# A change to a kernel

A Trainium2 kernel in Tile. Each change is traced through the code before it is run; then its result is given, and at the end why.

## The inputs

From the reference program:

~~~python
D_MODEL = 2048
BATCH = 1
SEQ = 256
DEPTH = 1
N_MIXERS = 3
N_HEADS = 16
HEAD_DIM = D_MODEL // N_HEADS
D_FF = 4 * D_MODEL
CONV_WIDTH = 31
MOBA_BLOCK = 256
MOBA_TOPK = 3
MOBA_Q_CHUNK = 16
FOX_Q_BLOCK = 128
NORM_EPS = 1e-6
NEG_INF = -1e30
LAYER_MIXERS = tuple(i % N_MIXERS for i in range(DEPTH))
N_CONV = LAYER_MIXERS.count(0)
N_MOBA = LAYER_MIXERS.count(1)
N_FOX = LAYER_MIXERS.count(2)
HEAD_DIM_2 = 128
N_HEADS_A = D_MODEL // 256
N_KV_A = max(1, N_HEADS_A // 4)
N_HEADS_B = D_MODEL // 256
GRID_W = 64
NA_ROWS = 8
NA_COLS = 16
Q_BLOCK = 128
ROPE_THETA = 10000.0
ROPE_AXIS_DIM = HEAD_DIM_2 // 2
D_FF_2 = -(-(8 * D_MODEL) // (3 * 256)) * 256
IN_SPLITS = (
    N_HEADS_A * HEAD_DIM_2,
    N_KV_A * HEAD_DIM_2,
    N_KV_A * HEAD_DIM_2,
    N_HEADS_B * HEAD_DIM_2,
    N_HEADS_B * HEAD_DIM_2,
    N_HEADS_B * HEAD_DIM_2,
    D_MODEL,
    D_MODEL,
)
D_IN = sum(IN_SPLITS)
_drawn_inputs = setup_inputs
def setup_inputs(seed=0):
    out = dict(first_inputs(seed))
    for name, value in second_inputs(seed + 1).items():
        if name != "x":
            out[name + "_2"] = value
    return out
def setup_inputs(seed=0):
    import zlib
    import numpy as np
    out = dict(_drawn_inputs(seed))
    spreads = {}
    factors = {'norm1_g': 4.596,
     'norm2_g': 3.33,
     'conv_b_in': 4.764,
     'conv_ln_g': 4.229,
     'conv_ln_b': 4.739,
     'conv_b_out': 2.927,
     'b_ada_2': 5.749,
     'norm1_w_2': 8.0,
     'q_norm_w_2': 8.0,
     'k_norm_w_2': 8.0,
     'nat_rpb_2': 51.242,
     'norm2_w_2': 6.909,
     'conv_dw_b': 3.667}
    for name, (base, spread) in spreads.items():
        noise = np.random.default_rng([zlib.crc32(name.encode()), seed]).standard_normal(out[name].shape)
        drawn = base * np.exp(spread * noise) if base else spread * noise
        out[name] = jnp.asarray(drawn.astype(out[name].dtype))
    for name, factor in factors.items():
        out[name] = (out[name] * factor).astype(out[name].dtype)
    return out
~~~

## The kernel

This version passes the check below.

~~~python
import math
from contextlib import ExitStack
import numpy as np
import concourse.bass as bass
import concourse.tile as tile
from concourse import mybir
F32 = mybir.dt.float32
F32R = mybir.dt.float32r
AF = mybir.ActivationFunctionType
ALU = mybir.AluOpType
AX = mybir.AxisListType
P = 128
D = 2048
KB = D // P
S = 256
HD = 128
GRID_W = 64
NA_ROWS = 8
NA_COLS = 16
CONV_W = 31
D_FF = 8192
D_FF2 = 5632
EPS = 1e-6
SCALE = HD ** -0.5
FF_GROUPS = (16, 14, 14)
AHEAD = 1
CONV_PACE = 1.1
QKV_ORDER = [8, 9, 10, 11, *range(8)] + [b + i for i in range(8) for b in (12, 20, 28)]
_VEC = [
    ("c", 16), ("c_2", 16), ("norm1_g", 16), ("norm2_g", 16), ("mod_b", 96),
    ("conv_b_in", 32), ("conv_dw_b", 16), ("conv_ln_g", 16), ("conv_ln_b", 16),
    ("conv_b_out", 16), ("norm1_w_2", 16), ("norm2_w_2", 16), ("b_ada_2", 96),
    ("final_w_2", 16), ("q_norm_w_2", 1), ("k_norm_w_2", 1), ("conv_dw_w", 16 * CONV_W),
]
VOFF = {}
_o = 0
for _n, _w in _VEC:
    VOFF[_n] = _o
    _o += _w
NVEC = _o
C_COS, C_SIN, C_ROT, C_FLIP, C_ID, C_MASK, NCONST = 0, 256, 512, 640, 768, 896, 960
class Builder:
    def __init__(self, ctx, tc, a):
        self.tc, self.nc, self.a = tc, tc.nc, a
        pool = lambda n, b, **k: ctx.enter_context(tc.tile_pool(name=n, bufs=b, **k))
        self.big = pool("big", 1)
        self.wp = pool("wp", 4)
        self.sp = pool("sp", 4)
        self.tp = pool("tp", 8)
        self.ps = pool("ps", 5, space=bass.MemoryType.PSUM)
        self.n = 0
        self.jobs = []
        self.rate = self.due = 0.0
        self.stages = []
        self.plan, self.ahead = self.weights(), []
    def nm(self, s):
        self.n += 1
        return f"{s}_{self.n}"
    def t1(self, w=S):
        return self.tp.tile([P, w], F32, tag="t1", name=self.nm("t1"))
    def t2(self):
        return self.tp.tile([P, 2, S], F32, tag="t2", bufs=2, name=self.nm("t2"))
    def small(self, w=16):
        return self.tp.tile([P, w], F32, tag="sm", bufs=4, name=self.nm("sm"))
    def keep(self, shape, name):
        return self.big.tile(shape, F32, tag=name, name=name)
    def mmps(self):
        return self.ps.tile([P, 2 * S], F32, tag="mm", name=self.nm("mm"))
    def aux(self):
        return self.ps.tile([P, 2 * S], F32, tag="aux", bufs=3, name=self.nm("aux"))
    def vec(self, name, i=0, n=1):
        o = VOFF[name] + i
        return self.vecs[:, o:o + n]
    def split(self, hi, lo, src):
        self.nc.scalar.copy(hi, src)
        self.nc.vector.tensor_tensor(out=lo, in0=src, in1=hi, op=ALU.subtract)
    def weights(self):
        a = self.a
        out = []
        for j in range(16):
            out += [(a["conv_in"][16 + j], 16, False), (a["conv_in"][j], 16)]
        out += [(a["conv_out"][j], 16) for j in range(16)]
        for g in range(4):
            out += [(a["w1"][g * 16 + j], 16) for j in range(16)]
            out += [(a["w2"][j][:, g * D:(g + 1) * D], 16) for j in range(16)]
        out += [(a["win"][b], 16) for b in QKV_ORDER]
        out += [(a["win"][b], 16) for b in (36, 52)]
        for j in range(16):
            if j < 15:
                out += [(a["win"][b + j + 1], 16) for b in (36, 52)]
            out.append((a["oab"][j], 16))
        out += [(a["wout"][j], 16) for j in range(16)]
        f0 = 0
        for n in FF_GROUPS:
            out += [((a["wg"] if j % 2 == 0 else a["wu"])[f0 + j // 2], 16) for j in range(2 * n)]
            out += [(a["wd"][j][:, f0 * P:(f0 + n) * P], n) for j in range(16)]
            f0 += n
        return out
    def take(self):
        while self.plan and len(self.ahead) <= AHEAD:
            self.ahead.append(self.load_w(*self.plan.pop(0)))
        return self.ahead.pop(0)
    def load_w(self, src, nk=16, parted=True):
        w = self.wp.tile([P, nk, P], F32, tag="wf", name=self.nm("wf"))
        self.nc.sync.dma_start(out=w, in_=src.rearrange("p (k c) -> p k c", c=P))
        if not parted:
            return w
        parts = []
        for k0 in range(0, nk, 8):
            n = min(8, nk - k0)
            wh = self.sp.tile([P, n, P], F32R, tag="wh", name=self.nm("wh"))
            wl = self.sp.tile([P, n, P], F32R, tag="wl", name=self.nm("wl"))
            self.split(wh, wl, w[:, k0:k0 + n, :])
            parts.append((wh, wl))
        return parts
    def mm(self, ps, w, k, x, first, last):
        wh, wl = w[k // 8]
        h, l = wh[:, k % 8, :], wl[:, k % 8, :]
        full = x.rearrange("p a t -> p (a t)")
        def main():
            self.nc.tensor.matmul(ps, lhsT=h, rhs=full, start=first, stop=last, skip_group_check=True)
        def corr():
            self.nc.tensor.matmul(ps[:, :S], lhsT=l, rhs=x[:, 0, :], start=False, stop=False, skip_group_check=True)
        if last:
            corr()
            main()
        else:
            main()
            corr()
    def mm_group(self, ws, x, ks, xs=None):
        xs = xs or ks
        pss = [self.mmps() for _ in ws]
        for i, (k, kx) in enumerate(zip(ks, xs)):
            for ps, w in zip(pss, ws):
                self.mm(ps, w, k, x[:, kx], i == 0, i == len(ks) - 1)
        return pss
    def linear(self, n, x, nk, evict, step=None, lead=3):
        j = 0
        while j < n:
            g = lead if j == 0 else 1
            g = min(g, n - j)
            ws = [self.take() for i in range(g)]
            pss = self.mm_group(ws, x, list(range(nk)))
            for i in range(g):
                evict(j + i, pss[i])
                if step:
                    step()
            j += g
    def total(self, ps, bias=None, out=None):
        nc = self.nc
        tb = self.t1()
        s = self.t1() if out is None else out
        if bias is None:
            nc.scalar.copy(tb, ps[:, S:])
        else:
            nc.scalar.activation(tb, ps[:, S:], AF.Identity, bias=bias)
        nc.vector.tensor_tensor(out=s, in0=ps[:, :S], in1=tb, op=ALU.add)
        return s
    def mod_part(self, src, part, cvec, bias, out):
        nc = self.nc
        H = D // 2
        red = self.small()
        for half in range(2):
            acc = self.wp.tile([P, H], F32, tag="acc", bufs=1, name=self.nm("acc"))
            c0 = part * D + half * H
            for k in range(0, KB, 2):
                w = self.wp.tile([P, 2, H], F32, tag="wf", name=self.nm("wm"))
                nc.sync.dma_start(out=w, in_=src[k * P:(k + 2) * P, c0:c0 + H].rearrange("(k p) c -> p k c", p=P))
                for i in range(2):
                    if k + i == 0:
                        nc.vector.tensor_scalar_mul(acc, w[:, 0], cvec[:, 0:1])
                    else:
                        nc.vector.scalar_tensor_tensor(out=acc, in0=w[:, i], scalar=cvec[:, k + i:k + i + 1], in1=acc,
                                                       op0=ALU.mult, op1=ALU.add)
                yield
            for g in range(2):
                tr = self.aux()
                for j in range(4):
                    nc.tensor.transpose(tr[:, j * P:(j + 1) * P], acc[:, (4 * g + j) * P:(4 * g + j + 1) * P],
                                        self.ident)
                nc.vector.tensor_reduce(out=red[:, 8 * half + 4 * g:8 * half + 4 * g + 4],
                                        in_=tr.rearrange("p (j k) -> p j k", k=P), op=ALU.add, axis=AX.X)
        nc.vector.tensor_add(out=out, in0=red, in1=bias)
        yield
    def mod_part_pe(self, src, part, cpad, bias, out):
        nc = self.nc
        row = self.aux()
        for k in range(KB):
            w = self.wp.tile([P, D], F32, tag="wf", name=self.nm("wm"))
            nc.sync.dma_start(out=w, in_=src[k * P:(k + 1) * P, part * D:(part + 1) * D])
            for j in range(4):
                nc.tensor.matmul(row[32 * j:32 * j + 32, :], lhsT=cpad[:, k], rhs=w[:, j * 512:(j + 1) * 512],
                                 start=(k == 0), stop=(k == KB - 1), skip_group_check=True)
            yield
        rows = self.t2().rearrange("p a t -> p (a t)")
        nc.scalar.copy(rows, row)
        tr = self.aux()
        for b in range(4):
            nc.tensor.transpose(tr[:, b * P:(b + 1) * P], rows[:, b * P:(b + 1) * P], self.ident)
        nc.vector.tensor_tensor(out=out.rearrange("p (j b) -> p j b", j=4),
                                in0=tr.rearrange("p (b j c) -> p j b c", b=4, j=4)[:, :, :, 0],
                                in1=bias.rearrange("p (j b) -> p j b", j=4), op=ALU.add)
        yield
    def run(self, gen):
        for _ in gen:
            pass
    def pace(self, rate):
        self.rate = rate
    def step(self, n=None):
        self.due += self.rate if n is None else n
        while self.due >= 1 and self.jobs:
            self.due -= 1
            while self.jobs:
                try:
                    next(self.jobs[0])
                    break
                except StopIteration:
                    self.jobs.pop(0)
        if not self.jobs:
            self.due = 0.0
    def flush(self):
        while self.jobs:
            self.step(1)
    def advance(self):
        for g in list(self.stages):
            try:
                next(g)
            except StopIteration:
                self.stages.remove(g)
    def rstd(self, ps, out=None):
        nc = self.nc
        v, y, t = self.t1(), self.t1(), self.t1()
        nc.scalar.activation(y, ps, AF.Sqrt, bias=self.eps)
        nc.vector.tensor_scalar_add(v, ps, EPS)
        nc.vector.reciprocal(y, y)
        nc.vector.tensor_tensor(out=t, in0=y, in1=y, op=ALU.mult)
        nc.vector.scalar_tensor_tensor(out=t, in0=t, scalar=-0.5, in1=v, op0=ALU.mult, op1=ALU.mult)
        r = self.t1() if out is None else out
        nc.vector.scalar_tensor_tensor(out=r, in0=t, scalar=1.5, in1=y, op0=ALU.add, op1=ALU.mult)
        return r
    def warm_sqrt(self, src):
        d = self.small(1)
        self.nc.scalar.activation(d, src, AF.Sqrt, scale=0.0, bias=self.eps)
    def sq_into(self, ps, src, first, last, ones=None):
        sq = self.t1()
        self.nc.scalar.activation(sq, src, AF.Square)
        self.nc.tensor.matmul(ps, lhsT=self.ones_d if ones is None else ones, rhs=sq, start=first, stop=last)
    def norm_to(self, dst, ps, a, b):
        nc = self.nc
        r = self.rstd(ps)
        for kb in range(KB):
            h = self.t1()
            nc.vector.tensor_tensor(out=h, in0=self.x[:, kb], in1=r, op=ALU.mult)
            h2 = self.t1()
            nc.scalar.activation(h2, h, AF.Identity, scale=a[:, kb:kb + 1], bias=b[:, kb:kb + 1])
            self.split(dst[:, kb, 0], dst[:, kb, 1], h2)
    def gain(self, name, sc, g):
        t = self.keep([P, 16], name)
        self.nc.vector.scalar_tensor_tensor(out=t, in0=sc, scalar=1.0, in1=g, op0=ALU.add, op1=ALU.mult)
        return t
    def actHL(self, tag):
        return self.big.tile([P, KB, 2, S], F32R, tag=tag, name=self.nm(tag))
    def head_norm_rope(self, q, w):
        nc = self.nc
        ps = self.aux()
        self.sq_into(ps[:, :S], q, True, True, ones=self.ones_h)
        r = self.rstd(ps[:, :S])
        nc.vector.scalar_tensor_tensor(out=q, in0=q, scalar=w, in1=r, op0=ALU.mult, op1=ALU.mult)
        yield
        yield
        rot = self.aux()
        nc.tensor.matmul(rot[:, :S], lhsT=self.rot, rhs=q, start=True, stop=True)
        ta, tb = self.t1(), self.t1()
        nc.vector.tensor_tensor(out=ta, in0=q, in1=self.cos, op=ALU.mult)
        nc.vector.tensor_tensor(out=tb, in0=rot[:, :S], in1=self.sin, op=ALU.mult)
        nc.vector.tensor_tensor(out=q, in0=ta, in1=tb, op=ALU.add)
    def tokens_first(self, v, out):
        nc = self.nc
        tr = self.aux()
        for kb in range(2):
            nc.tensor.transpose(tr[:, kb * P:(kb + 1) * P], v[:, kb * P:(kb + 1) * P], self.ident)
        nc.scalar.copy(out, tr[:, :S])
    def attend(self, q, k, v, dst, bias=None):
        nc = self.nc
        sc = self.aux()
        for b in range(2):
            nc.tensor.matmul(sc[:, b * S:(b + 1) * S], lhsT=q[:, b * P:(b + 1) * P], rhs=k,
                             start=(b == 0), stop=(b == 1), skip_group_check=True)
        p = self.t2()
        m, l = self.small(2), self.small(2)
        if bias is None:
            src = sc.rearrange("p (b k) -> p b k", b=2)
            scale = SCALE
        else:
            src = p
            scale = 1.0
            for b in range(2):
                nc.vector.scalar_tensor_tensor(out=p[:, b], in0=sc[:, b * S:(b + 1) * S], scalar=SCALE, in1=bias[b],
                                               op0=ALU.mult, op1=ALU.add)
        nc.vector.tensor_reduce(out=m, in_=src, op=ALU.max, axis=AX.X)
        nc.vector.tensor_scalar_mul(m, m, -scale)
        for b in range(2):
            nc.scalar.activation(p[:, b], src[:, b], AF.Exp, scale=scale, bias=m[:, b:b + 1],
                                 accum_out=l[:, b:b + 1])
        nc.vector.reciprocal(l, l)
        for b in range(2):
            nc.vector.tensor_scalar_mul(p[:, b], p[:, b], l[:, b:b + 1])
        yield
        yield
        tr = self.aux()
        for kb in range(2):
            for b in range(2):
                nc.tensor.transpose(tr[:, kb * S + b * P:kb * S + (b + 1) * P], p[:, b, kb * P:(kb + 1) * P], self.ident)
        pt = self.t2()
        nc.scalar.copy(pt.rearrange("p a t -> p (a t)"), tr)
        yield
        o = self.aux()
        for kb in range(2):
            nc.tensor.matmul(o[:, :S], lhsT=v[:, kb * P:(kb + 1) * P], rhs=pt[:, kb], start=(kb == 0), stop=(kb == 1))
        self.split(dst[:, 0], dst[:, 1], o[:, :S])
    def build(self):
        nc, a = self.nc, self.a
        vecs = self.vecs = self.keep([P, NVEC], "vecs")
        nc.sync.dma_start(out=vecs, in_=a["vecs"])
        const = self.keep([P, NCONST], "const")
        nc.sync.dma_start(out=const, in_=a["const"])
        self.cos, self.sin = const[:, C_COS:C_COS + S], const[:, C_SIN:C_SIN + S]
        self.rot, self.flip = const[:, C_ROT:C_ROT + P], const[:, C_FLIP:C_FLIP + P]
        self.ident = const[:, C_ID:C_ID + P]
        mask = const[:, C_MASK:C_MASK + GRID_W]
        self.ones_d = self.keep([P, P], "ones_d")
        nc.vector.memset(self.ones_d, 1.0 / D)
        self.eps = self.keep([P, 1], "eps")
        nc.vector.memset(self.eps, EPS)
        self.ones_h = self.keep([P, P], "ones_h")
        nc.vector.memset(self.ones_h, 1.0 / HD)
        x = self.x = self.keep([P, KB, S], "x")
        nc.sync.dma_start(out=x, in_=a["xT"].rearrange("p (k t) -> p k t", t=S))
        sc = self.keep([P, 32], "silu_c")
        nc.scalar.activation(sc, vecs[:, 0:32], AF.Silu)
        mods = self.keep([P, 192], "mods")
        mod = lambda b, i: mods[:, b * 96 + i * 16:b * 96 + (i + 1) * 16]
        co = self.big.tile([P, KB * S + KB * 32], F32, tag="m", name="co")
        cpad = co[:, KB * S:].rearrange("p (k c) -> p k c", c=32)
        co = co[:, :KB * S].rearrange("p (k t) -> p k t", t=S)
        nc.vector.memset(cpad, 0.0)
        nc.vector.tensor_copy(cpad[:, :, 0:1], sc[:, 0:16].unsqueeze(2))
        def mod_job_pe(i):
            return self.mod_part_pe(a["mod_w"], i, cpad, self.vec("mod_b", i * 16, 16), mod(0, i))
        def mod_job(b, i):
            return self.mod_part(a["mod_w"] if b == 0 else a["w_ada"], i, sc[:, b * 16:(b + 1) * 16],
                                 self.vec("mod_b" if b == 0 else "b_ada_2", i * 16, 16), mod(b, i))
        SH1, SC1, G1, SH2, SC2, G2 = range(6)
        st = self.aux()
        for kb in range(KB):
            self.sq_into(st[:, :S], x[:, kb], kb == 0, kb == KB - 1)
        xn = self.big.tile([P, KB, S], F32, tag="uHL", name="xn")
        r = self.rstd(st[:, :S])
        for kb in range(KB):
            nc.vector.tensor_tensor(out=xn[:, kb], in0=x[:, kb], in1=r, op=ALU.mult)
        self.run(mod_job_pe(SC1))
        self.run(mod_job_pe(SH1))
        a1 = self.gain("a1", mod(0, SC1), self.vec("norm1_g", 0, 16))
        h = self.actHL("hHL")
        for kb in range(KB):
            nc.scalar.activation(xn[:, kb], xn[:, kb], AF.Identity, scale=a1[:, kb:kb + 1],
                                 bias=mod(0, SH1)[:, kb:kb + 1])
            self.split(h[:, kb, 0], h[:, kb, 1], xn[:, kb])
        self.jobs = [mod_job_pe(G1), mod_job_pe(SC2), mod_job_pe(SH2)]
        self.pace(CONV_PACE)
        mean = self.aux()
        def conv_block(i, u):
            dst = co[:, i]
            w = lambda j: self.vec("conv_dw_w", i * CONV_W + j)
            nc.vector.tensor_scalar(out=dst, in0=u, scalar1=w(CONV_W - 1), scalar2=self.vec("conv_dw_b", i),
                                    op0=ALU.mult, op1=ALU.add)
            for j in range(CONV_W - 2, -1, -1):
                s = CONV_W - 1 - j
                nc.vector.scalar_tensor_tensor(out=dst[:, s:], in0=u[:, :S - s], scalar=w(j), in1=dst[:, s:],
                                               op0=ALU.mult, op1=ALU.add)
            nc.tensor.matmul(mean[:, :S], lhsT=self.ones_d, rhs=dst, start=(i == 0), stop=(i == KB - 1))
        for i in range(KB):
            w = self.take()
            ps = self.mmps()
            for k in range(KB):
                nc.tensor.matmul(ps[:, :S], lhsT=w[:, k], rhs=xn[:, k], start=(k == 0), stop=(k == KB - 1))
            sg = self.t1()
            nc.scalar.activation(sg, ps[:, :S], AF.Sigmoid, bias=self.vec("conv_b_in", i + 16))
            self.step()
            ps = self.mm_group([self.take()], h, list(range(KB)))[0]
            s = self.total(ps, bias=self.vec("conv_b_in", i))
            u = self.tp.tile([P, S], F32, tag="u", bufs=2, name=self.nm("u"))
            nc.vector.tensor_tensor(out=u, in0=s, in1=sg, op=ALU.mult)
            self.step()
            conv_block(i, u)
        self.warm_sqrt(sg[:, 0:1])
        mu = self.t1()
        nc.scalar.copy(mu, mean[:, :S])
        var = self.aux()
        for kb in range(KB):
            nc.vector.tensor_tensor(out=co[:, kb], in0=co[:, kb], in1=mu, op=ALU.subtract)
            self.sq_into(var[:, :S], co[:, kb], kb == 0, kb == KB - 1)
        r = self.rstd(var[:, :S])
        self.flush()
        s = self.actHL("uHL")
        for kb in range(KB):
            nc.vector.tensor_tensor(out=co[:, kb], in0=co[:, kb], in1=r, op=ALU.mult)
            t = self.t1()
            nc.scalar.activation(t, co[:, kb], AF.Silu, scale=self.vec("conv_ln_g", kb),
                                 bias=self.vec("conv_ln_b", kb))
            self.split(s[:, kb, 0], s[:, kb, 1], t)
        def residual(j, ps, g, bias=None, stat=None):
            t = self.total(ps, bias)
            nc.vector.scalar_tensor_tensor(out=x[:, j], in0=t, scalar=g[:, j:j + 1], in1=x[:, j],
                                           op0=ALU.mult, op1=ALU.add)
            if stat is not None:
                self.sq_into(stat, x[:, j], j == 0, j == KB - 1)
        g1 = self.keep([P, 16], "g1")
        nc.vector.tensor_scalar_add(g1, mod(0, G1), 1.0)
        st = self.aux()
        self.linear(16, s, KB,
                    lambda j, ps: residual(j, ps, g1, self.vec("conv_b_out", j), st[:, :S]))
        a2 = self.gain("a2", mod(0, SC2), self.vec("norm2_g", 0, 16))
        h = self.actHL("hHL")
        self.norm_to(h, st[:, :S], a2, mod(0, SH2))
        self.jobs = [mod_job(0, G2)] + [mod_job(1, i) for i in (SC1, SH1, G1)]
        self.pace(17 / 16)
        g2 = self.keep([P, 16], "g2")
        st = self.aux()
        for g in range(4):
            u = self.actHL("uHL")
            def ev_up(j, ps, u=u):
                t, r, v = self.total(ps), self.t1(), self.t1()
                nc.scalar.activation(r, t, AF.Relu)
                nc.scalar.activation(v, r, AF.Square)
                self.split(u[:, j, 0], u[:, j, 1], v)
            self.linear(16, h, KB, ev_up, step=self.step,
                        lead=3 if g == 0 else 1)
            if g == 0:
                self.pace(0.47)
                nc.vector.tensor_scalar_add(g2, mod(0, G2), 1.0)
            last = g == 3
            self.linear(16, u, KB,
                        lambda j, ps, last=last: residual(j, ps, g2, None, st[:, :S] if last else None),
                        step=self.step, lead=1)
        self.flush()
        a3 = self.gain("a3", mod(1, SC1), self.vec("norm1_w_2", 0, 16))
        h = self.actHL("hHL")
        self.norm_to(h, st[:, :S], a3, mod(1, SH1))
        NB = 8 * 6 * GRID_W
        att = self.big.tile([P, NB + 19 * S], F32, tag="m", name="att")
        bias = att[:, :NB].rearrange("p (h i c) -> p h i c", h=8, i=6)
        rows = att[:, NB:].rearrange("p (n t) -> p n t", t=S)
        kv, qg, vr = rows[:, 0:4], rows[:, 4:12], rows[:, 16:19]
        qk = rows[:, 12:16].rearrange("p (i n) t -> p i n t", n=2)
        rpb = a["rpb"]
        def build_bias():
            for hh in range(8):
                raw = self.t2().rearrange("p a t -> p (a t)")[:, :6 * GRID_W]
                for rl in range(2):
                    src = bass.AP(tensor=rpb.tensor, offset=(hh * 15 + 5 - rl) * 127, ap=[[1, 64], [127, 6], [1, 64]])
                    nc.sync.dma_start(out=raw[rl * 64:(rl + 1) * 64].rearrange("p (i c) -> p i c", i=6), in_=src)
                yield
                ps = self.aux()
                nc.tensor.matmul(ps[:, :6 * GRID_W], lhsT=self.flip, rhs=raw, start=True, stop=True)
                nc.vector.tensor_tensor(out=bias[:, hh], in0=ps[:, :6 * GRID_W].rearrange("p (i c) -> p i c", i=6),
                                        in1=mask.unsqueeze(1).to_broadcast([P, 6, GRID_W]), op=ALU.add)
        y = self.actHL("uHL")
        self.stages = [build_bias()]
        def value(t, out):
            self.tokens_first(t, out)
            yield
        def gqa(i):
            yield from self.attend(qg[:, i], kv[:, i // 4], kv[:, 2 + i // 4], y[:, i])
        def nat(t, i):
            v = vr[:, i % 3]
            self.tokens_first(t, v)
            bb = bias[:, i].rearrange("p i c -> p (i c)")
            yield from self.attend(qk[:, i % 2, 0], qk[:, i % 2, 1], v, y[:, 8 + i],
                                   bias=(bb[:, 2 * GRID_W:6 * GRID_W], bb[:, :4 * GRID_W]))
        def ev_qkv(j, ps):
            blk = QKV_ORDER[j]
            new = None
            if blk < 10:
                t = qg[:, blk] if blk < 8 else kv[:, blk - 8]
                self.total(ps, out=t)
                new = self.head_norm_rope(t, self.vec("q_norm_w_2" if blk < 8 else "k_norm_w_2"))
            elif blk < 12:
                new = value(self.total(ps), kv[:, blk - 8])
            elif blk < 28:
                n, i = (blk - 12) // 8, (blk - 12) % 8
                self.total(ps, out=qk[:, i % 2, n])
                if n:
                    new = gqa(i)
            else:
                new = nat(self.total(ps), blk - 28)
            self.advance()
            if new is not None:
                self.stages.append(new)
        self.jobs = [mod_job(1, SC2), mod_job(1, SH2)]
        self.pace(0.4)
        self.linear(len(QKV_ORDER), h, KB, ev_qkv, step=self.step)
        m = self.actHL("m")
        def gates(j):
            out = []
            for b in (36 + j, 52 + j):
                g = self.t1()
                nc.scalar.activation(g, self.total(self.mm_group([self.take()], h, list(range(16)))[0]),
                                     AF.Tanh, scale=0.5)
                out.append(g)
                self.advance()
            return out
        nxt = gates(0)
        for j in range(16):
            sa, sb = nxt
            if j < 15:
                nxt = gates(j + 1)
            while self.stages:
                self.advance()
            w = self.take()
            oa = self.total(self.mm_group([w], y, list(range(8)))[0])
            nc.vector.scalar_tensor_tensor(out=sa, in0=sa, scalar=1.0, in1=oa, op0=ALU.add, op1=ALU.mult)
            ob = self.total(self.mm_group([w], y, list(range(8, 16)))[0])
            nc.vector.scalar_tensor_tensor(out=sb, in0=sb, scalar=1.0, in1=ob, op0=ALU.add, op1=ALU.mult)
            nc.vector.tensor_tensor(out=sa, in0=sa, in1=sb, op=ALU.add)
            nc.scalar.mul(m[:, j, 0], sa, 0.5)
            nc.vector.scalar_tensor_tensor(out=m[:, j, 1], in0=sa, scalar=0.5, in1=m[:, j, 0],
                                           op0=ALU.mult, op1=ALU.subtract)
            self.step(1.2)
        self.flush()
        self.warm_sqrt(sb[:, 0:1])
        st = self.aux()
        self.linear(16, m, KB,
                    lambda j, ps: residual(j, ps, mod(1, G1), None, st[:, :S]), lead=1)
        a4 = self.gain("a4", mod(1, SC2), self.vec("norm2_w_2", 0, 16))
        h = self.actHL("hHL")
        self.norm_to(h, st[:, :S], a4, mod(1, SH2))
        self.jobs = [mod_job(1, G2)]
        self.pace(0.6)
        st = self.aux()
        f0 = 0
        for gi, n in enumerate(FF_GROUPS):
            u = self.actHL("uHL")
            tmp = {}
            def ev_ff(j, ps, u=u, tmp=tmp):
                t = self.total(ps)
                if j % 2 == 0:
                    g = self.t1()
                    nc.scalar.activation(g, t, AF.Silu)
                    tmp[j] = g
                else:
                    g = tmp.pop(j - 1)
                    v = self.t1()
                    nc.vector.tensor_tensor(out=v, in0=t, in1=g, op=ALU.mult)
                    self.split(u[:, j // 2, 0], u[:, j // 2, 1], v)
            self.linear(2 * n, h, KB, ev_ff,
                        step=self.step, lead=3 if gi == 0 else 1)
            last = gi == 2
            if last:
                self.warm_sqrt(u[:, n - 1, 0, 0:1])
            self.linear(16, u, n,
                        lambda j, ps, last=last: residual(j, ps, mod(1, G2), None, st[:, :S] if last else None),
                        lead=1)
            f0 += n
        r = self.rstd(st[:, :S])
        out = a["out"].rearrange("p (k t) -> p k t", t=S)
        for kb in range(KB):
            nc.vector.scalar_tensor_tensor(out=x[:, kb], in0=x[:, kb], scalar=self.vec("final_w_2", kb), in1=r,
                                           op0=ALU.mult, op1=ALU.mult)
            if kb % 4 == 3:
                nc.sync.dma_start(out=out[:, kb - 3:kb + 1], in_=x[:, kb - 3:kb + 1])
def _constants():
    f = np.float32
    t = np.arange(S)
    inv = (f(10000.0) ** (-np.arange(0, 64, 2, dtype=f) / f(64))).astype(f)
    ang = np.concatenate([(t // GRID_W).astype(f)[:, None] * inv, (t % GRID_W).astype(f)[:, None] * inv], axis=1)
    c = np.zeros((P, NCONST), f)
    c[:, C_COS:C_COS + S] = np.repeat(np.cos(ang).T, 2, axis=0)
    c[:, C_SIN:C_SIN + S] = np.repeat(np.sin(ang).T, 2, axis=0)
    for i in range(HD // 2):
        c[2 * i + 1, C_ROT + 2 * i] = -1.0
        c[2 * i, C_ROT + 2 * i + 1] = 1.0
    for r in range(2):
        for i in range(GRID_W):
            c[r * GRID_W + GRID_W - 1 - i, C_FLIP + r * GRID_W + i] = 1.0
    c[:, C_ID:C_ID + P] = np.eye(P, dtype=f)
    col = np.arange(P) % GRID_W
    cs = np.clip(col - NA_COLS // 2, 0, GRID_W - NA_COLS)[:, None]
    kc = np.arange(GRID_W)[None]
    c[:, C_MASK:C_MASK + GRID_W] = np.where((kc >= cs) & (kc < cs + NA_COLS), 0.0, -1e30)
    return c
def _blocks(w):
    k, n = w.shape
    return np.ascontiguousarray(w.reshape(k // P, P, n // P, P).transpose(2, 1, 0, 3)).reshape(n // P, P, k)
def _layout(i):
    i = {k: np.asarray(v) for k, v in i.items()}
    cols = []
    for name, w in _VEC:
        v = i[name]
        if name == "conv_dw_w":
            v = v[0].reshape(CONV_W, KB, P).transpose(2, 1, 0).reshape(P, -1)
        else:
            v = v.reshape(w, P).T
        cols.append(v)
    return {
        "vecs": np.ascontiguousarray(np.concatenate(cols, axis=1)),
        "const": _constants(),
        "xT": np.ascontiguousarray(i["x"][0].reshape(S, KB, P).transpose(2, 1, 0)).reshape(P, KB * S),
        "rpb": np.pad(i["nat_rpb_2"][0], ((0, 0), (0, 0), (48, 48))),
        "mod_w": np.ascontiguousarray(i["mod_w"][0]),
        "w_ada": np.ascontiguousarray(i["w_ada_2"][0]),
        "conv_in": _blocks(i["conv_w_in"][0]),
        "conv_out": _blocks(i["conv_w_out"][0]),
        "w1": _blocks(i["mlp_w1"][0]),
        "w2": _blocks(i["mlp_w2"][0]),
        "win": _blocks(i["w_in_2"][0]),
        "oab": np.concatenate([_blocks(i["w_oa_2"][0]), _blocks(i["w_ob_2"][0])], axis=2),
        "wout": _blocks(i["w_out_2"][0]),
        "wg": _blocks(i["w_ffn_gate_2"][0]),
        "wu": _blocks(i["w_ffn_up_2"][0]),
        "wd": _blocks(i["w_ffn_down_2"][0]),
    }
def kernel(**inputs):
    import concourse.bacc as bacc
    from concourse.bass_utils import run_bass_kernel_spmd
    arrays = _layout(inputs)
    nc = bacc.Bacc("TRN2", target_bir_lowering=False, num_devices=1)
    a = {}
    for name, arr in arrays.items():
        a[name] = nc.dram_tensor(f"in_{name}_dram", arr.shape, mybir.dt.from_np(arr.dtype), kind="ExternalInput").ap()
    a["out"] = nc.dram_tensor("out_0_dram", (P, KB * S), F32, kind="ExternalOutput").ap()
    with tile.TileContext(nc) as tc, ExitStack() as ctx:
        Builder(ctx, tc, a).build()
    r = run_bass_kernel_spmd(nc, [{f"in_{n}_dram": v for n, v in arrays.items()}], core_ids=[0])
    o = np.asarray(r.results[0]["out_0_dram"])
    return np.ascontiguousarray(o.reshape(P, KB, S).transpose(2, 1, 0)).reshape(1, S, D)
~~~

## The check

Each version is built for the chip and then run in the instruction-level simulator with its race detector on. The run must end, and the outputs must be finite and agree with the reference within bounds. A version can fail by a data race, a semaphore race, a deadlock, NaN or inf, wrong values, a read of memory that it has not written, or a refusal by the build. The simulator fills memory that was never written with NaN and refuses most reads of bytes that still belong to an earlier tile. Tile gives a tile its slot at its first write; tiles of one tag take their slots in the order in which the code first writes them, while other ready work may be reordered; a deadlock over slots is found when the kernel is built.

## Change 1, to the kernel above

~~~diff
--- before.py
+++ after.py
@@ -25,6 +25,9 @@
 FF_GROUPS = (16, 14, 14)
 AHEAD = 1
 CONV_PACE = 1.1
+NATIVE = tuple(range(16))
+PE_CONV = (14, 15)
+NDIAG = 28
 QKV_ORDER = [8, 9, 10, 11, *range(8)] + [b + i for i in range(8) for b in (12, 20, 28)]
 _VEC = [
     ("c", 16), ("c_2", 16), ("norm1_g", 16), ("norm2_g", 16), ("mod_b", 96),
@@ -52,6 +55,7 @@
         self.jobs = []
         self.rate = self.due = 0.0
         self.stages = []
+        self.ndiag = 0
         self.plan, self.ahead = self.weights(), []
     def nm(self, s):
         self.n += 1
@@ -78,7 +82,7 @@
         a = self.a
         out = []
         for j in range(16):
-            out += [(a["conv_in"][16 + j], 16, False), (a["conv_in"][j], 16)]
+            out += [(a["conv_in"][16 + j], 16, j not in NATIVE), (a["conv_in"][j], 16)]
         out += [(a["conv_out"][j], 16) for j in range(16)]
         for g in range(4):
             out += [(a["w1"][g * 16 + j], 16) for j in range(16)]
@@ -204,8 +208,8 @@
     def run(self, gen):
         for _ in gen:
             pass
-    def pace(self, rate):
-        self.rate = rate
+    def pace(self, rate, wait=0):
+        self.rate, self.due = rate, -wait * rate
     def step(self, n=None):
         self.due += self.rate if n is None else n
         while self.due >= 1 and self.jobs:
@@ -230,17 +234,30 @@
     def rstd(self, ps, out=None):
         nc = self.nc
         v, y, t = self.t1(), self.t1(), self.t1()
-        nc.scalar.activation(y, ps, AF.Sqrt, bias=self.eps)
+        nc.scalar.activation(y, ps, AF.Abs_reciprocal_sqrt, bias=self.eps)
         nc.vector.tensor_scalar_add(v, ps, EPS)
-        nc.vector.reciprocal(y, y)
         nc.vector.tensor_tensor(out=t, in0=y, in1=y, op=ALU.mult)
         nc.vector.scalar_tensor_tensor(out=t, in0=t, scalar=-0.5, in1=v, op0=ALU.mult, op1=ALU.mult)
         r = self.t1() if out is None else out
         nc.vector.scalar_tensor_tensor(out=r, in0=t, scalar=1.5, in1=y, op0=ALU.add, op1=ALU.mult)
         return r
-    def warm_sqrt(self, src):
+    def warm_rsqrt(self, src):
         d = self.small(1)
-        self.nc.scalar.activation(d, src, AF.Sqrt, scale=0.0, bias=self.eps)
+        self.nc.scalar.activation(d, src, AF.Abs_reciprocal_sqrt, scale=0.0, bias=self.eps)
+    def square_sum(self, ps, src, j):
+        nc = self.nc
+        if j == 0:
+            self.sqs = self.tp.tile([P, S], F32, tag="sqs", bufs=1, name=self.nm("sqs"))
+            nc.scalar.activation(self.sqs, src, AF.Square)
+            return
+        sq = self.t1()
+        nc.scalar.activation(sq, src, AF.Square)
+        if j < KB - 1:
+            nc.vector.tensor_tensor(out=self.sqs, in0=self.sqs, in1=sq, op=ALU.add)
+        if j == KB - 2:
+            nc.tensor.matmul(ps, lhsT=self.ones_d, rhs=self.sqs, start=True, stop=False)
+        if j == KB - 1:
+            nc.tensor.matmul(ps, lhsT=self.ones_d, rhs=sq, start=False, stop=True)
     def sq_into(self, ps, src, first, last, ones=None):
         sq = self.t1()
         self.nc.scalar.activation(sq, src, AF.Square)
@@ -250,10 +267,11 @@
         r = self.rstd(ps)
         for kb in range(KB):
             h = self.t1()
-            nc.vector.tensor_tensor(out=h, in0=self.x[:, kb], in1=r, op=ALU.mult)
-            h2 = self.t1()
-            nc.scalar.activation(h2, h, AF.Identity, scale=a[:, kb:kb + 1], bias=b[:, kb:kb + 1])
-            self.split(dst[:, kb, 0], dst[:, kb, 1], h2)
+            nc.vector.scalar_tensor_tensor(out=h, in0=self.x[:, kb], scalar=a[:, kb:kb + 1], in1=r,
+                                           op0=ALU.mult, op1=ALU.mult)
+            nc.scalar.activation(dst[:, kb, 0], h, AF.Identity, bias=b[:, kb:kb + 1])
+            nc.vector.scalar_tensor_tensor(out=dst[:, kb, 1], in0=h, scalar=b[:, kb:kb + 1], in1=dst[:, kb, 0],
+                                           op0=ALU.add, op1=ALU.subtract)
     def gain(self, name, sc, g):
         t = self.keep([P, 16], name)
         self.nc.vector.scalar_tensor_tensor(out=t, in0=sc, scalar=1.0, in1=g, op0=ALU.add, op1=ALU.mult)
@@ -340,8 +358,9 @@
         nc.scalar.activation(sc, vecs[:, 0:32], AF.Silu)
         mods = self.keep([P, 192], "mods")
         mod = lambda b, i: mods[:, b * 96 + i * 16:b * 96 + (i + 1) * 16]
-        co = self.big.tile([P, KB * S + KB * 32], F32, tag="m", name="co")
-        cpad = co[:, KB * S:].rearrange("p (k c) -> p k c", c=32)
+        co = self.big.tile([P, KB * S + KB * 32 + NDIAG * P], F32, tag="m", name="co")
+        diag = co[:, KB * S + KB * 32:].rearrange("p (n c) -> p n c", c=P)
+        cpad = co[:, KB * S:KB * S + KB * 32].rearrange("p (k c) -> p k c", c=32)
         co = co[:, :KB * S].rearrange("p (k t) -> p k t", t=S)
         nc.vector.memset(cpad, 0.0)
         nc.vector.tensor_copy(cpad[:, :, 0:1], sc[:, 0:16].unsqueeze(2))
@@ -353,7 +372,7 @@
         SH1, SC1, G1, SH2, SC2, G2 = range(6)
         st = self.aux()
         for kb in range(KB):
-            self.sq_into(st[:, :S], x[:, kb], kb == 0, kb == KB - 1)
+            self.square_sum(st[:, :S], x[:, kb], kb)
         xn = self.big.tile([P, KB, S], F32, tag="uHL", name="xn")
         r = self.rstd(st[:, :S])
         for kb in range(KB):
@@ -372,6 +391,18 @@
         def conv_block(i, u):
             dst = co[:, i]
             w = lambda j: self.vec("conv_dw_w", i * CONV_W + j)
+            if i in PE_CONV:
+                acc = self.mmps()
+                for j in range(CONV_W - 1, -1, -1):
+                    s = CONV_W - 1 - j
+                    d = diag[:, self.ndiag % NDIAG]
+                    self.ndiag += 1
+                    nc.scalar.activation(d, self.ident, AF.Identity, scale=w(j))
+                    nc.tensor.matmul(acc[:, s:S], lhsT=d, rhs=u[:, :S - s], start=(s == 0), stop=(j == 0),
+                                     skip_group_check=True)
+                nc.scalar.activation(dst, acc[:, :S], AF.Identity, bias=self.vec("conv_dw_b", i))
+                nc.tensor.matmul(mean[:, :S], lhsT=self.ones_d, rhs=dst, start=(i == 0), stop=(i == KB - 1))
+                return
             nc.vector.tensor_scalar(out=dst, in0=u, scalar1=w(CONV_W - 1), scalar2=self.vec("conv_dw_b", i),
                                     op0=ALU.mult, op1=ALU.add)
             for j in range(CONV_W - 2, -1, -1):
@@ -380,12 +411,16 @@
                                                op0=ALU.mult, op1=ALU.add)
             nc.tensor.matmul(mean[:, :S], lhsT=self.ones_d, rhs=dst, start=(i == 0), stop=(i == KB - 1))
         for i in range(KB):
-            w = self.take()
-            ps = self.mmps()
-            for k in range(KB):
-                nc.tensor.matmul(ps[:, :S], lhsT=w[:, k], rhs=xn[:, k], start=(k == 0), stop=(k == KB - 1))
             sg = self.t1()
-            nc.scalar.activation(sg, ps[:, :S], AF.Sigmoid, bias=self.vec("conv_b_in", i + 16))
+            if i in NATIVE:
+                w = self.take()
+                ps = self.mmps()
+                for k in range(KB):
+                    nc.tensor.matmul(ps[:, :S], lhsT=w[:, k], rhs=xn[:, k], start=(k == 0), stop=(k == KB - 1))
+                nc.scalar.activation(sg, ps[:, :S], AF.Sigmoid, bias=self.vec("conv_b_in", i + 16))
+            else:
+                s = self.total(self.mm_group([self.take()], h, list(range(KB)))[0])
+                nc.scalar.activation(sg, s, AF.Sigmoid, bias=self.vec("conv_b_in", i + 16))
             self.step()
             ps = self.mm_group([self.take()], h, list(range(KB)))[0]
             s = self.total(ps, bias=self.vec("conv_b_in", i))
@@ -393,13 +428,13 @@
             nc.vector.tensor_tensor(out=u, in0=s, in1=sg, op=ALU.mult)
             self.step()
             conv_block(i, u)
-        self.warm_sqrt(sg[:, 0:1])
+        self.warm_rsqrt(sg[:, 0:1])
         mu = self.t1()
         nc.scalar.copy(mu, mean[:, :S])
         var = self.aux()
         for kb in range(KB):
             nc.vector.tensor_tensor(out=co[:, kb], in0=co[:, kb], in1=mu, op=ALU.subtract)
-            self.sq_into(var[:, :S], co[:, kb], kb == 0, kb == KB - 1)
+            self.square_sum(var[:, :S], co[:, kb], kb)
         r = self.rstd(var[:, :S])
         self.flush()
         s = self.actHL("uHL")
@@ -410,11 +445,19 @@
                                  bias=self.vec("conv_ln_b", kb))
             self.split(s[:, kb, 0], s[:, kb, 1], t)
         def residual(j, ps, g, bias=None, stat=None):
+            if stat is not None and j == KB - 1 and bias is None:
+                t = self.t1()
+                nc.vector.scalar_tensor_tensor(out=t, in0=ps[:, S:], scalar=g[:, j:j + 1], in1=x[:, j],
+                                               op0=ALU.mult, op1=ALU.add)
+                nc.vector.scalar_tensor_tensor(out=x[:, j], in0=ps[:, :S], scalar=g[:, j:j + 1], in1=t,
+                                               op0=ALU.mult, op1=ALU.add)
+                self.square_sum(stat, x[:, j], j)
+                return
             t = self.total(ps, bias)
             nc.vector.scalar_tensor_tensor(out=x[:, j], in0=t, scalar=g[:, j:j + 1], in1=x[:, j],
                                            op0=ALU.mult, op1=ALU.add)
             if stat is not None:
-                self.sq_into(stat, x[:, j], j == 0, j == KB - 1)
+                self.square_sum(stat, x[:, j], j)
         g1 = self.keep([P, 16], "g1")
         nc.vector.tensor_scalar_add(g1, mod(0, G1), 1.0)
         st = self.aux()
@@ -424,7 +467,7 @@
         h = self.actHL("hHL")
         self.norm_to(h, st[:, :S], a2, mod(0, SH2))
         self.jobs = [mod_job(0, G2)] + [mod_job(1, i) for i in (SC1, SH1, G1)]
-        self.pace(17 / 16)
+        self.pace(17 / 11, 4)
         g2 = self.keep([P, 16], "g2")
         st = self.aux()
         for g in range(4):
@@ -437,6 +480,9 @@
             self.linear(16, h, KB, ev_up, step=self.step,
                         lead=3 if g == 0 else 1)
             if g == 0:
+                while len(self.jobs) > 3:
+                    self.due = 0.0
+                    self.step(1)
                 self.pace(0.47)
                 nc.vector.tensor_scalar_add(g2, mod(0, G2), 1.0)
             last = g == 3
@@ -498,7 +544,7 @@
             if new is not None:
                 self.stages.append(new)
         self.jobs = [mod_job(1, SC2), mod_job(1, SH2)]
-        self.pace(0.4)
+        self.pace(0.1)
         self.linear(len(QKV_ORDER), h, KB, ev_qkv, step=self.step)
         m = self.actHL("m")
         def gates(j):
@@ -526,9 +572,9 @@
             nc.scalar.mul(m[:, j, 0], sa, 0.5)
             nc.vector.scalar_tensor_tensor(out=m[:, j, 1], in0=sa, scalar=0.5, in1=m[:, j, 0],
                                            op0=ALU.mult, op1=ALU.subtract)
-            self.step(1.2)
+            self.step(1.9)
         self.flush()
-        self.warm_sqrt(sb[:, 0:1])
+        self.warm_rsqrt(sb[:, 0:1])
         st = self.aux()
         self.linear(16, m, KB,
                     lambda j, ps: residual(j, ps, mod(1, G1), None, st[:, :S]), lead=1)
@@ -536,7 +582,7 @@
         h = self.actHL("hHL")
         self.norm_to(h, st[:, :S], a4, mod(1, SH2))
         self.jobs = [mod_job(1, G2)]
-        self.pace(0.6)
+        self.pace(0.6, 4)
         st = self.aux()
         f0 = 0
         for gi, n in enumerate(FF_GROUPS):
@@ -557,7 +603,7 @@
                         step=self.step, lead=3 if gi == 0 else 1)
             last = gi == 2
             if last:
-                self.warm_sqrt(u[:, n - 1, 0, 0:1])
+                self.warm_rsqrt(u[:, n - 1, 0, 0:1])
             self.linear(16, u, n,
                         lambda j, ps, last=last: residual(j, ps, mod(1, G2), None, st[:, :S] if last else None),
                         lead=1)
~~~

### Trace

1. The diff, hunk by hunk.
- Constants: `NATIVE` (0..15), `PE_CONV` (14, 15), `NDIAG = 28`; a counter `ndiag`.
- `weights`: the third field becomes `j not in NATIVE`.
- `pace(rate, wait=0)`: sets `self.due = -wait * rate`.
- `rstd`, `warm_rsqrt`: `Abs_reciprocal_sqrt` replaces `Sqrt` plus reciprocal.
- `square_sum`: new tag `sqs`, bufs=1, 1 KiB; two matmuls into a stat bank.
- `norm_to`: the gain is folded into a Vector op, and the split is done in place.
- `co`: 28 diagonal blocks added under tag `m`.
- x statistics and variance use `square_sum`.
- `conv_block`: a PE path for i = 14, 15, using an `mm` bank and `diag`.
- Gate loop: a branch on `NATIVE`; `sg` is created earlier.
- `residual`: a two-op path at j = 15 without bias.
- Pacing: `pace(17/11, 4)` with a catch-up loop, `pace(0.1)`, `step(1.9)`, `pace(0.6, 4)`.

2. Space. `co` is 4096 + 512 + 28·128 = 8192 floats, equal to `actHL("m")` (16·2·256 = 8192), so tag `m` stays at 32768 B. Only `sqs` is new.
- big: vecs 898·4 = 3592, const 3840, ones 1024, eps 4, x 16384, silu 128, mods 768, three 32768 buffers = 98304, six gains 384. Total 124428.
- wp: 4·8192 + 4096 = 36864. sp: 8·4096 = 32768.
- tp: 8192 + 4096 + 256 + 2048 + 1024 = 15616.
- Sum 209676 B plus a few dozen bytes of padding, against about 208 KiB that the Trainium skill's SBUF page gives as usable. It fits.

3. `weights` and gates. Every j is in `NATIVE`, so `j not in NATIVE` is False and `load_w` returns the plain tile, as `w[:, k]` expects. The else branch is never reached. `sg = self.t1()` gets its slot only at the Sigmoid write, so moving the call changes no slot order.

4. `rstd`. y = 1/sqrt(v); t = y·y; t = −0.5·t·v; r = (t + 1.5)·y is one Newton step, so table error is squared away. The Trainium skill's ScalarE page warns of accuracy for `Rsqrt` and `Reciprocal`; it does not mention this function. Whether the enum member is supported cannot be read from the printed lines; no printed line contradicts it. In `warm_rsqrt`, scale 0 with bias eps gives a finite value, provided the source is finite.

5. `square_sum`. At j = 0 Square writes all of `sqs`. For j = 1..14, `sqs += sq`. At j = 14, after the add, the matmul with `start=True` takes squares 0..14; j = 15 adds the last with `stop=True`. Sixteen squares are counted once each. Can bufs=1 block? Each new `sqs` is first written after the previous pass's j = 14 matmul appears in code, and no two passes overlap. The stat bank is now first written at j = 14, so it holds an `aux` slot for less time. No cycle.

6. `norm_to`. h = x·a·r; hi = h + b written as F32R; lo = (h + b) − hi. This agrees with the former split, and `dst[:, kb, 0]` is written before it is read.

7. PE convolution. j runs 30..0, s = 0..30. s = 0 starts over columns 0..255, so every later `acc[:, s:S]` finds written columns; the PSUM page's rule that a matmul without the first flag adds where the bit is set gives accumulation. `d` is ident scaled per row by w(j), so d.T @ u gives w(j)·u shifted by s. The 29th diagonal reuses block 0, a write after the first matmul's read, an overlap within one tile that Tile orders. `diag` and `cpad` are sliced before `co` is rebound; blocks end at 8192, in bounds. Operands are F32 SBUF, output one `mm` bank. The bias arrives in the evacuating activation. Closed.

8. `residual` at j = 15: t = hi2·g + x, then x = ps[:, :S]·g + t. Each Vector op has one PSUM tensor input. The algebra matches total·g + x. This path needs `g[:, 15]` written, as do the other trips.

9. Pacing: does every reader of `mods` still follow its job? `mod_part` yields 8 times per half; `tensor_add(out=out, ...)` runs on the 17th `next`, after 16 weight yields.
- Conv jobs: `self.flush()` precedes every use of G1, SC2, SH2.
- MLP: due = −6.18; 16 steps at 17/11 end at 12·17/11 = 18.5, so 18 nexts. The 18th pops G2, leaving 3 jobs, and `while len(self.jobs) > 3` would catch any shortfall. `g2` is safe. SC1, SH1, G1 finish by the flush.
- Attention: `pace(0.1)` gives about 3 nexts, then 1.9·16; `flush` before the wout linear covers the remainder. The transposes now land after the stages are drained, so `aux` and `sm` are not squeezed.

10. FFN: `self.jobs = [mod_job(1, G2)]` and `self.pace(0.6, 4)`. No flush follows. Is G2 ready for the first down projection, whose lambda passes `mod(1, G2)`? Group 0 has n = 16, so `self.linear(2 * n, ...)` calls `step` 32 times. due starts at −2.4: after 4 calls it is 0, after 6 calls 1.2 (first `next`), and by call 32 the total is 28·0.6 = 16.8. That is 16 nexts, one short of 17.

11. Check of that count. The 1st next ends at the yield for k = 0 of half 0; the 8th at k = 14; the 9th reduces half 0 and ends at k = 0 of half 1; the 16th ends at k = 14 of half 1. The transposes for half 1 and the `tensor_add` into `mods[:, 176:192]` belong to the 17th. Before the change, due was 0.0 after the flush and 32·0.6 = 19.2 gave 19 nexts, so the write came first. The down `linear` passes no `step`, so its 16 residuals all come in code before the 17th next, which occurs in group 1's up projection.

12. Consequence. `residual(0, ps, mod(1, G2), ...)` reads `g[:, 0:1]` = column 176 of `mods`. Nothing has written columns 176..191: other jobs write other 16-column blocks, and `mods` has its own bufs=1 tag. Tile orders accesses by the order of the code, so the later write is placed after these reads and cannot supply them. The bytes hold the simulator's NaN fill, and x[:, j] = t·NaN + x becomes NaN in all 16 blocks, then in the output.

13. Weighing. Steps 2 to 8 close, apart from support for the activation function. The certain fault on every schedule is step 10: the wait of 4 steps leaves the G2 modulation unwritten when group 0's residuals use it. It is a read of never-written bytes inside an otherwise written tile; since those bytes are filled with NaN rather than owned by an earlier tile, the expected form is NaN in x, with a reported unwritten read as the alternative.

Verdict before the run: it produces NaN or inf (chance of passing: 4 in 100).

### Result

The version read memory that it had not written, or went out of bounds.

~~~text
RuntimeError: Attempt to read data for sbuf tensor mods_84 (id: 13) accessed memory that's uninitialized
~~~

## Trying a fix

Steps 10 to 12 found this: `mods_84` is the tile `mods`, whose columns 176 to 191 are read before the 17th `next` of `mod_job(1, G2)`. A repair must finish the job before group 0's down projection; flushing there holds at any pace. Other `mods` readers already have a guard.

~~~diff
--- before.py
+++ after.py
@@ -602,4 +602,6 @@
             self.linear(2 * n, h, KB, ev_ff,
                         step=self.step, lead=3 if gi == 0 else 1)
+            if gi == 0:
+                self.flush()
             last = gi == 2
             if last:
~~~

The flush runs the 17th `next`, hence `tensor_add` into `mod(1, G2)`, in code before the first residual of group 0, and the 18th empties `jobs`. Its two transposes use `aux` banks one after another while `st` is still unwritten, so no slot cycle is expected, and no space is added. What remains is a fault that the early stop hid, above all the accuracy of `Abs_reciprocal_sqrt` or the final comparison. Chance of passing: 90 in 100.

The patched version passed the check.

The pass confirms the cause: with G2 written before group 0's residuals, the read is gone and the outputs agree. The patch cures the fault and keeps the wait of 4 steps, giving up only the pacing of the job's tail; a higher rate in `self.pace(0.6, 4)` is another place. "Its two transposes" is false: half 1 has eight, in two `aux` tiles. The patched version was not run on a chip.

## Why change 1 failed

The deciding rule comes from the code: order of writing decides which value a read gets, so a job whose 17th resumption writes `mod(1, G2)` must reach it before the first reader in code. Before the change `due` started at 0.0, and 32·0.6 = 19.2 left room for the 17th next without a flush. A chip would be harmed: residuals would use leftover bytes as the G2 modulation (not run there).

The trace in hindsight. The cause was right, but the form forecast was not. Steps 10 and 11 decided it, and their count of 16 nexts against 17 holds. Step 11's "gave 19 nexts" is false: `mod_part` has 17 yields, so the 18th next ends it and empties `self.jobs`; the write still came first. Step 13 is false in "the expected form is NaN in x": the simulator refused the read itself, the form kept there as the alternative. Step 12 is false in the same way where "x[:, j] = t·NaN + x becomes NaN in all 16 blocks, then in the output": the run stopped at the read, so no such output was reported. The failing run settles that the build accepts `Abs_reciprocal_sqrt`, step 4's open doubt; the patched version's pass settles its values, in the simulator only. Tile's ordering and the support for `Abs_reciprocal_sqrt` rested on code that is not printed.

To carry over. When a change delays or slows a paced background job, count the generator's resumptions up to the first code line that reads its result, including the one that writes it, and look for a flush between.
